# A change to a kernel

A Trainium2 kernel in Tile for eight cores. Each change is traced through the code before it is run; then its result is given, and at the end why.

## The inputs

From the reference program:

~~~python
D_MODEL = 1024
BATCH = 1
SEQ = 1024
DEPTH = 2
MIX_WIDTH = D_MODEL
ATT_WIDTH = MIX_WIDTH // 2
FOURIER_WIDTH = MIX_WIDTH - ATT_WIDTH
N_HEADS = 8
HEAD_DIM = ATT_WIDTH // (2 * N_HEADS)
V_HEAD_DIM = 2 * HEAD_DIM
N_FGROUPS = 4
FGROUP_DIM = FOURIER_WIDTH // N_FGROUPS
IN_COLS = 3 * ATT_WIDTH + FOURIER_WIDTH
D_FF = ((8 * D_MODEL + 3 * 256 - 1) // (3 * 256)) * 256
Q_BLOCK = 128
LN_EPS = 1e-5
SUBLN_EPS = 1e-5
ALPHA = (2.0 * DEPTH) ** 0.25
BETA = (8.0 * DEPTH) ** -0.25
LAMBDA_STD = 0.1
kernel_name = 'hymba_diffattn_fnet_deepnorm_encoder'
_drawn_inputs = setup_float32
def setup_float32(seed: int = 0) -> dict:
    key = jax.random.key(0)
    ks = jax.random.split(key, 16)
    f32 = jnp.float32
    nrm = lambda k, shape: jax.random.normal(k, shape, f32)
    return {
        'x': nrm(ks[0], (BATCH, SEQ, D_MODEL)),
        'ln_in_g': 1.0 + 0.01 * nrm(ks[1], (D_MODEL,)),
        'ln_in_b': 0.01 * nrm(ks[2], (D_MODEL,)),
        'w_in': nrm(ks[3], (DEPTH, D_MODEL, IN_COLS)) * D_MODEL ** -0.5,
        'lam_params': LAMBDA_STD * nrm(ks[4], (DEPTH, 4, HEAD_DIM)),
        'subln_g': 1.0 + 0.01 * nrm(ks[5], (DEPTH, V_HEAD_DIM)),
        'w_f': nrm(ks[6], (DEPTH, N_FGROUPS, FGROUP_DIM, FGROUP_DIM)) * FGROUP_DIM ** -0.5,
        'b_f': 0.01 * nrm(ks[7], (DEPTH, FOURIER_WIDTH)),
        'w_o': nrm(ks[8], (DEPTH, MIX_WIDTH, D_MODEL)) * (MIX_WIDTH ** -0.5 * BETA),
        'ln1_g': 1.0 + 0.01 * nrm(ks[9], (DEPTH, D_MODEL)),
        'ln1_b': 0.01 * nrm(ks[10], (DEPTH, D_MODEL)),
        'w_gu': nrm(ks[11], (DEPTH, D_MODEL, 2 * D_FF)) * D_MODEL ** -0.5,
        'w_down': nrm(ks[12], (DEPTH, D_FF, D_MODEL)) * (D_FF ** -0.5 * BETA),
        'ln2_g': 1.0 + 0.01 * nrm(ks[13], (DEPTH, D_MODEL)),
        'ln2_b': 0.01 * nrm(ks[14], (DEPTH, D_MODEL)),
    }
def setup_float32(seed=0):
    import zlib
    import numpy as np
    out = dict(_drawn_inputs(seed))
    spreads = {}
    factors = {'ln_in_g': 4.741,
     'ln_in_b': 2.824,
     'lam_params': 4.736,
     'subln_g': 35.763,
     'b_f': 33.919,
     'ln1_g': 3.685,
     'ln1_b': 3.479,
     'ln2_g': 3.815,
     'ln2_b': 3.603}
    for name, (base, spread) in spreads.items():
        noise = np.random.default_rng([zlib.crc32(name.encode()), seed]).standard_normal(out[name].shape)
        drawn = base * np.exp(spread * noise) if base else spread * noise
        out[name] = __import__('jax').numpy.asarray(drawn.astype(out[name].dtype))
    for name, factor in factors.items():
        out[name] = (out[name] * factor).astype(out[name].dtype)
    return out
def setup_inputs():
    return {k: jnp.asarray(v).astype(jnp.bfloat16) for k, v in setup_float32(0).items()}
~~~

## The kernel

This version passes the check below.

~~~python
import math
import numpy as np
import concourse.bass as bass
from concourse import mybir
BF = mybir.dt.bfloat16
H = mybir.dt.float16
F = mybir.dt.float32
FR = mybir.dt.float32r
AF = mybir.ActivationFunctionType
OP = mybir.AluOpType
AX = mybir.AxisListType
GROUPS = [list(range(8))]
ALPHA = (2.0 * 2) ** 0.25
EPS = 1e-5
NB = 12
def input_shard_spec():
    eight = ("core_a", "core_b", "hbm")
    return {
        "x": (None, eight, None),
        "w_f": (None, ("core_a", "core_b"), None, "hbm"),
        "b_f": (None, eight),
    }
def _tables():
    n = np.arange(1024)
    tt = np.arange(512).reshape(256, 2).T.reshape(512)
    ang = 2 * np.pi * ((np.outer(n[:512], tt)) % 1024) / 1024
    cs = np.stack([np.cos(ang) / 32, np.sin(ang) / 32])
    cs = cs.reshape(2, 4, 128, 512).transpose(2, 0, 1, 3).reshape(128, 2 * 4 * 512)
    m = np.arange(128)
    ang = 2 * np.pi * ((np.outer(m, m)) % 128) / 128
    cc = np.stack([np.cos(ang), np.sin(ang)]).transpose(1, 0, 2).reshape(128, 256) / math.sqrt(128)
    alt = np.where(n % 2 == 0, 1.0, -1.0).reshape(8, 128).T / 32
    ident = np.eye(128)
    small = np.concatenate([cc, ident, alt], 1).astype(np.float16)
    slopes = 2.0 ** -np.arange(1, 9)
    aug = np.zeros((8, 3, 2, 1024), np.float32)
    for c in range(8):
        s = slopes[c]
        aug[c, 0, 0] = s * n
        aug[c, 0, 1] = 1
        aug[c, 1, 0] = -1
        aug[c, 1, 1] = s * n
        aug[c, 2, 0] = 1
        aug[c, 2, 1] = -s * n
    d = -2.0 * np.maximum(m[None, :] - m[:, None], 0)
    diag = np.stack([s * d for s in slopes]).astype(np.float16)
    return cs.astype(np.float16), small, aug, diag, ident.astype(np.float32)
def kernel(tc, ins, outs):
    nc = tc.nc
    V, S, G, T = nc.vector, nc.scalar, nc.gpsimd, nc.tensor
    cs_np, small_np, aug_np, diag_np, ident_np = _tables()
    cs_d = nc.inline_tensor(cs_np, name="cs_tab")
    small_d = nc.inline_tensor(small_np, name="small_tab")
    aug_d = nc.inline_tensor(aug_np, name="aug_tab")
    diag_d = nc.inline_tensor(diag_np, name="diag_tab")
    ident_d = nc.inline_tensor(ident_np, name="ident_tab")
    pid = nc.scalar.partition_id()
    from contextlib import ExitStack, contextmanager
    with ExitStack() as es:
        cp = es.enter_context(tc.sbuf_pool(name="const", bufs=1))
        wp = es.enter_context(tc.sbuf_pool(name="wring", bufs=NB))
        ap = es.enter_context(tc.sbuf_pool(name="acts", bufs=1))
        tp = es.enter_context(tc.sbuf_pool(name="tmp", bufs=3))
        pp = es.enter_context(tc.psum_pool(name="psc", bufs=1))
        cur = [None]
        def bank(pool, tag, bufs, dt=F, cols=512):
            return pool.tile([128, cols], dt, tag=tag, bufs=bufs, name="ps" + tag)
        def bA():
            return bank(cur[0], "A", 3)
        def bB():
            return bank(cur[0], "B", 3)
        def bS():
            return bank(cur[0], "S", 3, F, 1024)
        def bC():
            return bank(pp, "C", 2)
        def bCh():
            return bank(pp, "C", 2, H, 1024)
        def phase(name):
            @contextmanager
            def f():
                with tc.psum_pool(name=name, bufs=1) as p:
                    cur[0] = p
                    yield
                cur[0] = None
            return f()
        pieces = {}
        gate = [None]
        def gated(d):
            if gate[0] is not None:
                tc.add_manual_dep(d.ins, gate[0].ins.name, mybir.DependencyInfo(mybir.DependencyClass.Sync, mybir.DependencyReason.DATA), reason="gate")
            return d
        def dma(out, in_):
            return gated(nc.sync.dma_start(out=out, in_=in_))
        def wtile(key):
            t = wp.tile([128, 4096], BF, tag="w", name="w")
            pieces[key] = t
            return t
        def load_in(l, half, q):
            w = ins["w_in"][l].rearrange("(k p) n -> p k n", p=128)
            c0 = 1024 if half == "vu" else 0
            t = wtile((l, half, q))
            dma(out=t[:].rearrange("p (k n) -> p k n", k=4), in_=w[:, 4 * q:4 * q + 4, c0:c0 + 1024])
        def load_o(l):
            wa = ins["w_o"][l, 0:512].rearrange("(r p) n -> p r n", p=64)
            wf = ins["w_o"][l, 512:1024].rearrange("(r p) n -> p r n", p=64)
            for q in range(2):
                t = wtile((l, "o", q))
                tv = t[:].rearrange("p (k n) -> p k n", k=4)
                dma(out=tv[0:64], in_=wa[:, 4 * q:4 * q + 4, :])
                dma(out=tv[64:128], in_=wf[:, 4 * q:4 * q + 4, :])
        def load_ffn(l):
            wg = ins["w_gu"][l].rearrange("(k p) n -> p k n", p=128)
            wd = ins["w_down"][l].rearrange("(k p) n -> p k n", p=128)
            for i in range(6):
                for j in (2 * i, 2 * i + 1):
                    if j < 11:
                        t = wtile((l, "gu", j))
                        tv = t[:].rearrange("p (k n) -> p k n", k=8)
                        dma(out=tv[:, :, 0:256], in_=wg[:, :, 256 * j:256 * j + 256])
                        dma(out=tv[:, :, 256:512], in_=wg[:, :, 2816 + 256 * j:2816 + 256 * j + 256])
                t = wtile((l, "dn", i))
                n = min(4, 22 - 4 * i)
                dma(out=t[:, 0:n * 1024].rearrange("p (k n) -> p k n", k=n), in_=wd[:, 4 * i:4 * i + n, :])
        bc = {}
        bcsrc = {"in_g": ins["ln_in_g"][:], "in_b": ins["ln_in_b"][:]}
        for l in range(2):
            for n in ("ln1_g", "ln1_b", "ln2_g", "ln2_b"):
                bcsrc[f"{n}{l}"] = ins[n][l]
        def load_bc(*keys):
            for key in keys:
                t = ap.tile([128, 1024], BF, tag="bc", bufs=4, name="bc")
                dma(out=t[:], in_=bcsrc[key].unsqueeze(0).to_broadcast([128, 1024]))
                bc[key] = t
        xt = cp.tile([128, 1024], BF, name="xt")
        nc.sync.dma_start(out=xt[:], in_=ins["x"][0])
        load_bc("in_g", "in_b")
        load_in(0, "qk", 0)
        ident32 = cp.tile([128, 128], F, name="ident32")
        nc.scalar.dma_start(out=ident32[:], in_=ident_d[:, :])
        QK3 = cp.tile([128, 3, 1024], FR, name="QK3")
        Q, KL, KR = QK3[:, 0, :], QK3[:, 1, :], QK3[:, 2, :]
        for b in (32, 96):
            nc.scalar.dma_start(out=QK3[b:b + 2].bitcast(F), in_=aug_d[bass.ds(pid, 1)].rearrange("o i r n -> (o r) i n"))
        load_in(0, "qk", 1)
        D = cp.tile([128, 128], H, name="D")
        nc.scalar.dma_start(out=D[:], in_=diag_d[bass.ds(pid, 1)].rearrange("o r n -> (o r) n"))
        load_in(0, "vu", 0)
        load_in(0, "vu", 1)
        small = cp.tile([128, 392], H, name="small")
        nc.sync.dma_start(out=small[:], in_=small_d[:, :])
        lamt = cp.tile([128, 256], BF, name="lamt")
        nc.sync.dma_start(out=lamt[:], in_=ins["lam_params"].rearrange("l a d -> (l a d)").unsqueeze(0).to_broadcast([128, 256]))
        wf_sb = cp.tile([128, 2, 64], BF, name="wf_sb")
        nc.sync.dma_start(out=wf_sb[:], in_=ins["w_f"].rearrange("l o c d -> c (l o) d"))
        prow = cp.tile([32, 128], BF, name="prow")
        G.memset(prow[:], 0.0)
        nc.sync.dma_start(out=prow[0:2, 0:64], in_=ins["subln_g"][:, :])
        nc.sync.dma_start(out=prow[0:2, 64:128], in_=ins["b_f"][:, :])
        nc.sync.dma_start(out=prow[2:4, 0:64], in_=ins["b_f"][:, :])
        CS = cp.tile([128, 2, 4, 512], H, name="CS")
        ident16 = small[:, 256:384]
        cch = small[:, 0:256].rearrange("p (a c) -> p a c", a=2)
        alt = small[:, 384:392]
        nhalf = cp.tile([128, 8], F, name="nhalf")
        G.memset(nhalf[:], -0.5)
        aident = cp.tile([128, 128], F, name="aident")
        G.tensor_scalar(out=aident[:], in0=ident32[:], scalar1=ALPHA, scalar2=None, op0=OP.mult)
        v_sb = cp.tile([128, 8, 64], H, name="v_sb")
        u_sb = cp.tile([128, 8, 128], H, name="u_sb")
        mixR = cp.tile([128, 8, 128], H, name="mixR")
        qsc = cp.tile([128, 1], F, name="qsc")
        V.memset(qsc[0:64, :], 32.0 ** -0.5)
        V.memset(qsc[64:128, :], 1.0)
        HALF = (slice(0, 512), slice(512, 1024))
        def ln_begin(zh, g):
            st = tp.tile([128, 2, 6], F, name="st")
            for i in range(2):
                V.bn_stats(out=st[:, i, :], in_=zh[i])
            mv = tp.tile([128, 2], F, name="mv")
            V.bn_aggr(out=mv[:], in_=st[:])
            ve = tp.tile([128, 1], F, name="ve")
            V.tensor_scalar(out=ve[:], in0=mv[:, 1:2], scalar1=EPS, scalar2=None, op0=OP.add)
            rs = tp.tile([128, 1], F, name="rs")
            G.tensor_tensor(out=rs[:], in0=ve[:], in1=nhalf[:, 0:1], op=OP.pow)
            A = ap.tile([128, 1024], F, name="A")
            for i in range(2):
                V.scalar_tensor_tensor(out=A[:, HALF[i]], in0=zh[i], scalar=mv[:, 0:1], in1=bc[g][:, HALF[i]], op0=OP.subtract, op1=OP.mult)
            return A, rs
        def ln_end(out, A, rs, b, i):
            V.scalar_tensor_tensor(out=out[:, HALF[i]], in0=A[:, HALF[i]], scalar=rs[:], in1=bc[b][:, HALF[i]], op0=OP.mult, op1=OP.add)
        def to_inproj(zh, g, b):
            A, rs = ln_begin(zh, g)
            hres = ap.tile([128, 1024], F, tag="hres", bufs=2, name="hres")
            hi = ap.tile([128, 8, 128], H, name="hi")
            lo = ap.tile([128, 8, 128], H, name="lo")
            pss = []
            for i in range(2):
                ln_end(hres, A, rs, b, i)
                ps = bB()
                pss.append(ps)
                for k in range(4):
                    kt = 4 * i + k
                    T.transpose(ps[:, 128 * k:128 * k + 128], hres[:, 128 * kt:128 * kt + 128], ident32[:])
                S.activation(hi[:, 4 * i:4 * i + 4, :].rearrange("p k r -> p (k r)"), ps[:], AF.Copy)
            for i in range(2):
                V.tensor_tensor(
                    out=lo[:, 4 * i:4 * i + 4, :].rearrange("p k r -> p (k r)"),
                    in0=pss[i][:],
                    in1=hi[:, 4 * i:4 * i + 4, :].rearrange("p k r -> p (k r)"),
                    op=OP.subtract,
                )
            return hi, lo, hres
        def inproj(l, hi, lo):
            qk = ap.tile([128, 8, 128], FR, name="qk")
            banks = [bA(), bA()]
            for half in range(2):
                w = pieces[(l, "qk", half)][:].rearrange("p (k n) -> p k n", k=4)
                for x, src in enumerate((hi, lo)):
                    for s in range(8):
                        p = banks[s // 4]
                        o = 128 * (s % 4)
                        for k in range(4):
                            for side in range(2):
                                T.matmul(
                                    p[64 * side:64 * side + 64, o:o + 128],
                                    lhsT=w[:, k, 512 * side + 64 * s:512 * side + 64 * s + 64],
                                    rhs=src[:, 4 * half + k, :],
                                    start=(half == 0 and x == 0 and s % 4 == 0 and k == 0),
                                    stop=(half == 1 and x == 1 and s % 4 == 3 and k == 3),
                                    skip_group_check=True,
                                )
            S.activation(qk[:, 0:4, :].rearrange("p s r -> p (s r)"), banks[0][:], AF.Copy, scale=qsc[:])
            V.tensor_scalar(out=qk[:, 4:8, :].rearrange("p s r -> p (s r)"), in0=banks[1][:], scalar1=qsc[:], scalar2=None, op0=OP.mult)
            pat = "R p S f -> S p R f"
            v3 = lambda t, b: t[b:b + 32, :].rearrange("p (r f) -> p r f", r=8)
            with tc.collective(replica_groups=GROUPS, shared_outs=[v_sb[:], u_sb[:], QK3[:]], sems=3) as cc:
                n = [0, 0]
                for m, dst, p0 in ((0, Q, 0), (0, KL, 64), (1, KR, 64)):
                    for c in range(2):
                        n[m] += cc.remote_dma_broadcast_einops(v3(dst, 64 * c), qk[p0 + 32 * c:p0 + 32 * c + 32], remote_sem=cc.sems[m], rearrange=pat)
                trig = cc.last_trigger
                if l == 0:
                    gate[0] = trig
                    for a in range(2):
                        dma(out=CS[:, a].rearrange("p k n -> p (k n)"), in_=cs_d[:, 2048 * a:2048 * a + 2048])
                    gate[0] = None
                pv, pu = bB(), bB()
                for kt in range(8):
                    w = pieces[(l, "vu", kt // 4)][:].rearrange("p (k n) -> p k n", k=4)
                    for i, p in enumerate((pv, pu)):
                        T.matmul(p[:], lhsT=hi[:, kt, :], rhs=w[:, kt % 4, 512 * i:512 * i + 512], start=kt == 0, stop=kt == 7)
                vs = ap.tile([128, 8, 64], H, name="vs")
                us = ap.tile([128, 8, 128], H, name="us")
                usv = us[:].rearrange("p (g h) c -> p g h c", h=2)
                puv = pu[:].rearrange("p (g c) -> p g c", g=4)
                S.activation(usv[:, :, 0, :], puv, AF.Copy)
                V.tensor_copy(vs[:], pv[:].rearrange("p (s d) -> p s d", s=8))
                G.tensor_copy(usv[:, :, 1, :], usv[:, :, 0, :])
                cc.wait_inc(cc.sems[0], n[0], acquire=[QK3[:, 0:2]])
                m = cc.remote_dma_broadcast_einops(v_sb[:], vs[:], remote_sem=cc.sems[2], rearrange=pat)
                m += cc.remote_dma_broadcast_einops(u_sb[:], us[:], remote_sem=cc.sems[2], rearrange=pat)
                trig = cc.last_trigger
                cc.wait_inc(cc.sems[1], n[1], acquire=[QK3[:, 2:3]])
                cc.wait_inc(cc.sems[2], m, acquire=[v_sb[:], u_sb[:]])
            return trig
        def fourier_weights(l):
            ab = ap.tile([128, 2, 128], H, tag="ab", bufs=2, name="ab")
            ps = bC()
            for i in range(2):
                T.matmul(ps[:, 64 * i:64 * i + 64], lhsT=cch[:, i, :], rhs=wf_sb[:, l, :], start=True, stop=True)
            for i in range(2):
                V.tensor_copy(ab[:, 0, 64 * i:64 * i + 64], ps[:, 0:64])
                V.tensor_scalar(out=ab[:, 1, 64 * i:64 * i + 64], in0=ps[:, 64:128], scalar1=2.0 * i - 1, scalar2=None, op0=OP.mult)
            return ab
        def attention(l, ab, mixT):
            st = {}
            def fourier_g():
                uf = ap.tile([128, 2, 4, 128], H, name="uf")
                V.tensor_tensor(out=uf[:, 0], in0=u_sb[:, 0:4, :], in1=u_sb[:, 4:8, :], op=OP.add)
                V.tensor_tensor(out=uf[:, 1], in0=u_sb[:, 0:4, :], in1=u_sb[:, 4:8, :], op=OP.subtract)
                g = ap.tile([128, 2, 512], H, name="g")
                g5 = tp.tile([128, 1], H, name="g5")
                for a in range(2):
                    pg = bC()
                    for e in range(2):
                        for kt in range(4):
                            o = 256 * e
                            T.matmul(pg[:, o:o + 256], lhsT=uf[:, e, kt, :], rhs=CS[:, a, kt, 256 * e:256 * e + 256], start=e == 0 and kt == 0, stop=e == 1 and kt == 3, skip_group_check=True)
                    if a == 0:
                        S.activation(g[:, a, :], pg[:], AF.Copy)
                    else:
                        V.tensor_copy(g[:, a, :], pg[:])
                p5 = bC()
                for kt in range(4):
                    T.matmul(p5[:, 0:1], lhsT=uf[:, 0, kt, :], rhs=alt[:, kt:kt + 1], start=kt == 0, stop=kt == 3)
                V.tensor_copy(g5[:], p5[:, 0:1])
                st["g"] = g, g5, p5
            def fourier_y():
                g, g5, p6 = st["g"]
                py = bC()
                for a in range(2):
                    T.matmul(py[:], lhsT=ab[:, a, :], rhs=g[:, a, :], start=a == 0, stop=a == 1)
                T.matmul(p6[:, 1:2], lhsT=ab[:, 0, :], rhs=g5[:], start=True, stop=True)
                b0, b1 = pT[0:64, 2 + l:3 + l], pT[64:128, l:l + 1]
                m = mixT[64:128].rearrange("p s r -> p (s r)")
                S.activation(m[:, 0:512].rearrange("p (j e) -> p e j", e=2), py[0:64, :].rearrange("p (e j) -> p e j", e=2), AF.Identity, bias=b0)
                V.tensor_scalar(out=m[:, 1022:512:-2], in0=py[64:128, 1:256], scalar1=b1, scalar2=None, op0=OP.add)
                V.tensor_scalar(out=m[:, 1023:512:-2], in0=py[64:128, 256:512], scalar1=b1, scalar2=None, op0=OP.add)
                S.activation(m[:, 512:513], p6[64:128, 1:2], AF.Identity, bias=b1)
            def scores(t):
                bs = [bS(), bS()]
                q = slice(128 * t, 128 * t + 128)
                for c in range(2):
                    T.matmul(bs[c][:, q], lhsT=ident16, rhs=D[:], start=True, stop=False, skip_group_check=True)
                for h in range(2):
                    lo_, hi_, mid = 512 * h, 512 * h + 512, 128 * t + 128
                    seg = []
                    if mid > lo_:
                        seg.append((KL, lo_, min(hi_, mid)))
                    if mid < hi_:
                        seg.append((KR, max(lo_, mid), hi_))
                    for i, (kk, a, b) in enumerate(seg):
                        for c in range(2):
                            T.matmul(
                                bs[c][:, a:b],
                                lhsT=Q[64 * c:64 * c + 34, q],
                                rhs=kk[64 * c:64 * c + 34, a:b],
                                start=i == 0 and t // 4 != h,
                                stop=i == len(seg) - 1,
                                skip_group_check=True,
                            )
                st["s", t] = bs
            def soft(t, c):
                if c == 0:
                    st["p", t] = ap.tile([128, 2, 1024], H, tag="P", bufs=3, name="P")
                    st["nm", t] = tp.tile([128, 2], F, name="nm")
                    st["l", t] = tp.tile([128, 2], F, name="l")
                bs, nm, ls = st["s", t], st["nm", t], st["l", t]
                V.tensor_reduce(out=nm[:, c:c + 1], in_=bs[c][:], axis=AX.X, op=OP.max, negate=True)
                S.activation(st["p", t][:, c, :], bs[c][:], AF.Exp, bias=nm[:, c:c + 1], accum_out=ls[:, c:c + 1])
            def coef(t, c):
                ls = st["l", t]
                dg = tp.tile([128, 128], H, name=f"dg{c}")
                if c == 0:
                    G.tensor_scalar(out=dg[:], in0=ident16, scalar1=ls[:, 0:1], scalar2=neglam[:, l:l + 1], op0=OP.mult, op1=OP.mult)
                    st["dg", t] = [None, dg]
                    return
                G.tensor_scalar(out=dg[:], in0=ident16, scalar1=ls[:, 1:2], scalar2=None, op0=OP.mult)
                st["dg", t][0] = dg
                p = tp.tile([128, 1], F, name="lp")
                G.tensor_scalar(out=p[:], in0=ls[:, 0:1], scalar1=ls[:, 1:2], scalar2=None, op0=OP.mult)
                e = tp.tile([128, 1], F, name="e")
                G.tensor_scalar(out=e[:], in0=p[:], scalar1=p[:], scalar2=EPS, op0=OP.mult, op1=OP.mult)
                st["e", t] = e
            def at(t, half):
                if half == 0:
                    st["a", t] = ap.tile([128, 8, 128], H, tag="AT", bufs=2, name="AT")
                P = st["p", t]
                ps = bC()
                for k in range(4):
                    kt = 4 * half + k
                    for c in range(2):
                        T.matmul(ps[:, 128 * k:128 * k + 128], lhsT=P[:, c, 128 * kt:128 * kt + 128], rhs=st["dg", t][c][:], start=k == 0 and c == 0, stop=k == 3 and c == 1, skip_group_check=True)
                out = st["a", t][:, 4 * half:4 * half + 4, :].rearrange("p k q -> p (k q)")
                if half == 0:
                    S.activation(out, ps[:], AF.Copy)
                else:
                    V.tensor_copy(out, ps[:])
            def pv(t):
                ps = bC()
                for kt in range(8):
                    T.matmul(ps[:, 0:64], lhsT=st["a", t][:, kt, :], rhs=v_sb[:, kt, :], start=kt == 0, stop=kt == 7)
                o = tp.tile([128, 64], F, name="o")
                S.activation(o[:], ps[:, 0:64], AF.Copy)
                ss = tp.tile([128, 1], F, name="ss")
                junk = tp.tile([128, 64], F, name="junk")
                S.activation(junk[:], ps[:, 0:64], AF.Square, accum_out=ss[:])
                ve = tp.tile([128, 1], F, name="ve2")
                G.tensor_scalar(out=ve[:], in0=ss[:], scalar1=1.0 / 64, scalar2=st["e", t][:], op0=OP.mult, op1=OP.add)
                rs = tp.tile([128, 1], F, name="rs2")
                G.tensor_tensor(out=rs[:], in0=ve[:], in1=nhalf[:, 0:1], op=OP.pow)
                if t % 2 == 1:
                    st["on", t // 2] = tp.tile([128, 2, 64], H, name="on")
                G.tensor_scalar(out=st["on", t // 2][:, t % 2, :], in0=o[:], scalar1=rs[:], scalar2=None, op0=OP.mult)
            def oT(j):
                ps = bCh()
                for t in range(2):
                    T.transpose(ps[0:64, 128 * t:128 * t + 128], st["on", j][:, t, :], ident16)
                S.activation(mixT[0:64, 2 * j:2 * j + 2, :].rearrange("p s r -> p (s r)"), ps[0:64, 0:256], AF.Copy, scale=gsub[:, l:l + 1])
            E = mybir.EngineType
            with tc.manual_schedule(engines={E.PE, E.Activation, E.DVE}):
                for n in range(11):
                    t = 7 - n
                    if n < 8:
                        scores(t)
                    if n == 3:
                        fourier_y()
                    if n >= 4 and n % 2 == 0:
                        oT(t // 2 + 2)
                    if 0 <= n - 2 < 8:
                        pv(t + 2)
                    if n < 8:
                        soft(t, 0)
                        coef(t, 0)
                    if 0 <= n - 1 < 8:
                        at(t + 1, 0)
                    if n < 8:
                        soft(t, 1)
                        coef(t, 1)
                    if 0 <= n - 1 < 8:
                        at(t + 1, 1)
                    if n == 2:
                        fourier_g()
        def oproj(l, hres, mixT):
            pat = "R p S f -> S p R f"
            zb = [bB(), bB()]
            for half in range(2):
                T.matmul(zb[half][:], lhsT=aident[:], rhs=hres[:, HALF[half]], start=True, stop=False)
            with tc.collective(replica_groups=GROUPS, shared_outs=[mixR[:]], sems=1) as cc:
                n = cc.remote_dma_broadcast_einops(mixR[64:128], mixT[64:128], remote_sem=cc.sems[0], rearrange=pat)
                n += cc.remote_dma_broadcast_einops(mixR[0:64], mixT[0:64], remote_sem=cc.sems[0], rearrange=pat)
                cc.wait_inc(cc.sems[0], n, acquire=[mixR[:]])
            for half in range(2):
                for r in range(8):
                    w = pieces[(l, "o", r // 4)][:].rearrange("p (k n) -> p k n", k=4)
                    T.matmul(zb[half][:], lhsT=mixR[:, r, :], rhs=w[:, r % 4, HALF[half]], start=False, stop=r == 7)
            return [z[:] for z in zb]
        def ffn(l, zh):
            A, rs = ln_begin(zh, f"ln1_g{l}")
            t16 = ap.tile([128, 1024], H, name="t16")
            h1T = ap.tile([128, 8, 128], H, name="h1T")
            for i in range(2):
                ln_end(t16, A, rs, f"ln1_b{l}", i)
                ps = bCh()
                for k in range(4):
                    kt = 4 * i + k
                    T.transpose(ps[:, 128 * k:128 * k + 128], t16[:, 128 * kt:128 * kt + 128], ident16)
                out = h1T[:, 4 * i:4 * i + 4, :].rearrange("p k r -> p (k r)")
                if i == 0:
                    S.activation(out, ps[:, 0:512], AF.Copy)
                else:
                    V.tensor_copy(out, ps[:, 0:512])
            hres = ap.tile([128, 1024], F, tag="hres", bufs=2, name="hres")
            for i in range(2):
                ln_end(hres, A, rs, f"ln1_b{l}", i)
            acc = [bB(), bB()]
            def gu(j):
                p = bA()
                w = pieces[(l, "gu", j)][:].rearrange("p (k n) -> p k n", k=8)
                for kt in range(8):
                    T.matmul(p[:], lhsT=h1T[:, kt, :], rhs=w[:, kt, :], start=kt == 0, stop=kt == 7)
                th = tp.tile([128, 256], F, name="th")
                S.activation(th[:], p[:, 0:256], AF.Tanh, scale=0.5)
                x1 = tp.tile([128, 256], F, name="x1")
                V.scalar_tensor_tensor(out=x1[:], in0=th[:], scalar=1.0, in1=p[:, 0:256], op0=OP.add, op1=OP.mult)
                act = tp.tile([128, 256], H, name="act")
                V.scalar_tensor_tensor(out=act[:], in0=x1[:], scalar=0.5, in1=p[:, 256:512], op0=OP.mult, op1=OP.mult)
                return act
            def tr(j):
                ps = bCh()
                for i in range(2):
                    T.transpose(ps[:, 128 * i:128 * i + 128], acts[j][:, 128 * i:128 * i + 128], ident16)
                aT = tp.tile([128, 256], H, name="aT")
                S.activation(aT[:], ps[:, 0:256], AF.Copy)
                aTs[j] = aT
            def down(j, halves=(0, 1)):
                for i in range(2):
                    kt = 2 * j + i
                    w = pieces[(l, "dn", kt // 4)][:].rearrange("p (k n) -> p k n", k=4)
                    for half in halves:
                        T.matmul(acc[half][:], lhsT=aTs[j][:, 128 * i:128 * i + 128], rhs=w[:, kt % 4, HALF[half]], start=kt == 0, stop=kt == 21)
            acts, aTs = {}, {}
            zs = ap.tile([128, 1024], F, tag="zs", bufs=1, name="zs")
            with tc.manual_schedule(engines={mybir.EngineType.PE}):
                for j in range(11):
                    acts[j] = gu(j)
                    if j >= 1:
                        tr(j - 1)
                    if 2 <= j < 10:
                        down(j - 2)
                down(8, (0,))
                down(9, (0,))
                tr(10)
                down(8, (1,))
                down(10, (0,))
                down(9, (1,))
                down(10, (1,))
            for i in range(2):
                V.scalar_tensor_tensor(out=zs[:, HALF[i]], in0=hres[:, HALF[i]], scalar=ALPHA, in1=acc[i][:], op0=OP.mult, op1=OP.add)
            return [zs[:, HALF[0]], zs[:, HALF[1]]]
        es2 = ExitStack()
        es2.enter_context(phase("pin"))
        hi, lo, hres = to_inproj([xt[:, HALF[0]], xt[:, HALF[1]]], "in_g", "in_b")
        for l in range(2):
            gate[0] = inproj(l, hi, lo)
            load_bc(f"ln1_g{l}", f"ln1_b{l}", f"ln2_g{l}", f"ln2_b{l}")
            load_o(l)
            load_ffn(l)
            gate[0] = None
            if l == 0:
                for half, q in (("qk", 0), ("qk", 1), ("vu", 0), ("vu", 1)):
                    load_in(1, half, q)
                prow32 = cp.tile([32, 128], F, name="prow32")
                G.tensor_copy(prow32[:], prow[:])
                pps = bC()
                T.transpose(pps[:, 0:32], prow32[:], ident32[0:32, 0:32])
                pT = cp.tile([128, 32], F, name="pT")
                V.tensor_copy(pT[:], pps[:, 0:32])
                lsum = cp.tile([128, 4], F, name="lsum")
                lprod = cp.tile([128, 4, 32], F, name="lprod")
                lv = lamt[:].rearrange("p (m k d) -> p m k d", m=4, k=2)
                V.tensor_tensor(out=lprod[:], in0=lv[:, :, 0, :], in1=lv[:, :, 1, :], op=OP.mult)
                V.tensor_reduce(out=lsum[:], in_=lprod[:], axis=AX.X, op=OP.add)
                lexp = cp.tile([128, 2, 2], F, name="lexp")
                S.activation(lexp[:].rearrange("p a b -> p (a b)"), lsum[:], AF.Exp)
                neglam = cp.tile([128, 2], F, name="neglam")
                V.tensor_tensor(out=neglam[:], in0=lexp[:, :, 1], in1=lexp[:, :, 0], op=OP.subtract)
                gsub = cp.tile([64, 2], F, name="gsub")
                for k in range(2):
                    li = 0.8 - 0.6 * math.exp(-0.3 * k)
                    V.tensor_scalar(out=neglam[:, k:k + 1], in0=neglam[:, k:k + 1], scalar1=-li, scalar2=None, op0=OP.add)
                    V.tensor_scalar(out=gsub[:, k:k + 1], in0=pT[0:64, k:k + 1], scalar1=1.0 - li, scalar2=None, op0=OP.mult)
                abs_ = [fourier_weights(k) for k in range(2)]
            mixT = ap.tile([128, 8, 128], H, name="mixT")
            es2.close()
            with phase("patt"):
                attention(l, abs_[l], mixT)
            es2.enter_context(phase("pmm"))
            zh = ffn(l, oproj(l, hres, mixT))
            if l == 0:
                hi, lo, hres = to_inproj(zh, "ln2_g0", "ln2_b0")
        A, rs = ln_begin(zh, "ln2_g1")
        es2.close()
        yo = ap.tile([128, 1024], BF, name="yo")
        ov = outs[0][0].rearrange("(r p) f -> p r f", p=128)
        evs = [wp.tile([128, 4096], BF, tag="w", name="w") for _ in range(2)]
        evs = [t[:].rearrange("p (r f) -> p r f", r=8) for t in evs]
        with tc.collective(replica_groups=GROUPS, shared_outs=evs, sems=2) as cc:
            for h in range(2):
                ln_end(yo, A, rs, "ln2_b1", h)
                n = cc.remote_dma_broadcast_einops(evs[h], yo[:, HALF[h]], remote_sem=cc.sems[h], repeat="R p f -> S p R f")
                cc.wait_inc(cc.sems[h], n, acquire=[evs[h]])
                nc.sync.dma_start(out=ov[:, :, HALF[h]], in_=evs[h])
~~~

## The check

Each version is built for the chip and then run in the instruction-level simulator with its race detector on. The run must end, and the outputs must be finite and agree with the reference within bounds. A version can fail by a data race, a semaphore race, a deadlock, NaN or inf, wrong values, a read of memory that it has not written, or a refusal by the build. The simulator fills memory that was never written with NaN and refuses most reads of bytes that still belong to an earlier tile. Tile gives a tile its slot at its first write; tiles of one tag take their slots in the order in which the code first writes them, while other ready work may be reordered; a deadlock over slots is found when the kernel is built. The race detector takes semaphore waits and drains, with what follows from them, as order. Queue order serves between TensorE's matmuls and transposes, except in the row-tile case below; on another engine it does not order a compute instruction's write after an earlier compute instruction's read, whatever the distance. It also counts as data races, when nothing orders them, two engines on one PSUM bank and 32-partition quadrant, reads included; two matmuls from different row tiles of one tiling mode into one bank and quadrant; and two Pool instructions in which different Q7 cores both read or both write the same 16 partitions, the cores being counted from each operand's start partition. A wait on an engine's compute instruction covers its earlier compute instructions. Most reads of SBUF or PSUM bytes last written under another tensor's name are refused, padding included.

## Change 1, to the kernel above

~~~diff
--- before.py
+++ after.py
@@ -108,19 +108,23 @@
                 tv = t[:].rearrange("p (k n) -> p k n", k=4)
                 dma(out=tv[0:64], in_=wa[:, 4 * q:4 * q + 4, :])
                 dma(out=tv[64:128], in_=wf[:, 4 * q:4 * q + 4, :])
-        def load_ffn(l):
+        def load_ffn(l, k0, k1):
+            seq = []
             wg = ins["w_gu"][l].rearrange("(k p) n -> p k n", p=128)
             wd = ins["w_down"][l].rearrange("(k p) n -> p k n", p=128)
-            for i in range(6):
-                for j in (2 * i, 2 * i + 1):
-                    if j < 11:
-                        t = wtile((l, "gu", j))
-                        tv = t[:].rearrange("p (k n) -> p k n", k=8)
-                        dma(out=tv[:, :, 0:256], in_=wg[:, :, 256 * j:256 * j + 256])
-                        dma(out=tv[:, :, 256:512], in_=wg[:, :, 2816 + 256 * j:2816 + 256 * j + 256])
+            def gu(j):
+                t = wtile((l, "gu", j))
+                tv = t[:].rearrange("p (k n) -> p k n", k=8)
+                dma(out=tv[:, :, 0:256], in_=wg[:, :, 256 * j:256 * j + 256])
+                dma(out=tv[:, :, 256:512], in_=wg[:, :, 2816 + 256 * j:2816 + 256 * j + 256])
+            def dn(i):
                 t = wtile((l, "dn", i))
                 n = min(4, 22 - 4 * i)
                 dma(out=t[:, 0:n * 1024].rearrange("p (k n) -> p k n", k=n), in_=wd[:, 4 * i:4 * i + n, :])
+            for i in range(6):
+                seq += [(gu, j) for j in (2 * i, 2 * i + 1) if j < 11] + [(dn, i)]
+            for f, i in seq[k0:k1]:
+                f(i)
         bc = {}
         bcsrc = {"in_g": ins["ln_in_g"][:], "in_b": ins["ln_in_b"][:]}
         for l in range(2):
@@ -274,44 +278,48 @@
             return ab
         def attention(l, ab, mixT):
             st = {}
-            def fourier_g():
-                uf = ap.tile([128, 2, 4, 128], H, name="uf")
-                V.tensor_tensor(out=uf[:, 0], in0=u_sb[:, 0:4, :], in1=u_sb[:, 4:8, :], op=OP.add)
-                V.tensor_tensor(out=uf[:, 1], in0=u_sb[:, 0:4, :], in1=u_sb[:, 4:8, :], op=OP.subtract)
-                g = ap.tile([128, 2, 512], H, name="g")
-                g5 = tp.tile([128, 1], H, name="g5")
-                for a in range(2):
-                    pg = bC()
-                    for e in range(2):
-                        for kt in range(4):
-                            o = 256 * e
-                            T.matmul(pg[:, o:o + 256], lhsT=uf[:, e, kt, :], rhs=CS[:, a, kt, 256 * e:256 * e + 256], start=e == 0 and kt == 0, stop=e == 1 and kt == 3, skip_group_check=True)
-                    if a == 0:
-                        S.activation(g[:, a, :], pg[:], AF.Copy)
-                    else:
-                        V.tensor_copy(g[:, a, :], pg[:])
+            def fourier_g(a):
+                if a == 0:
+                    uf = ap.tile([128, 2, 4, 128], H, name="uf")
+                    V.tensor_tensor(out=uf[:, 0], in0=u_sb[:, 0:4, :], in1=u_sb[:, 4:8, :], op=OP.add)
+                    V.tensor_tensor(out=uf[:, 1], in0=u_sb[:, 0:4, :], in1=u_sb[:, 4:8, :], op=OP.subtract)
+                    st["uf"] = uf
+                    st["g"] = ap.tile([128, 2, 512], H, name="g"), tp.tile([128, 1], H, name="g5")
+                uf = st["uf"]
+                g, g5 = st["g"]
+                pg = bS()
+                for e in range(2):
+                    for kt in range(4):
+                        o = 256 * e
+                        T.matmul(pg[:, o:o + 256], lhsT=uf[:, e, kt, :], rhs=CS[:, a, kt, 256 * e:256 * e + 256], start=e == 0 and kt == 0, stop=e == 1 and kt == 3, skip_group_check=True)
+                if a == 0:
+                    S.activation(g[:, a, :], pg[:, 0:512], AF.Copy)
+                    return
                 p5 = bC()
                 for kt in range(4):
                     T.matmul(p5[:, 0:1], lhsT=uf[:, 0, kt, :], rhs=alt[:, kt:kt + 1], start=kt == 0, stop=kt == 3)
+                V.tensor_copy(g[:, a, :], pg[:, 0:512])
                 V.tensor_copy(g5[:], p5[:, 0:1])
-                st["g"] = g, g5, p5
+                st["p5"] = p5
             def fourier_y():
-                g, g5, p6 = st["g"]
-                py = bC()
+                g, g5 = st["g"]
+                p6 = st["p5"]
+                py = bS()
                 for a in range(2):
-                    T.matmul(py[:], lhsT=ab[:, a, :], rhs=g[:, a, :], start=a == 0, stop=a == 1)
+                    T.matmul(py[:, 0:512], lhsT=ab[:, a, :], rhs=g[:, a, :], start=a == 0, stop=a == 1)
                 T.matmul(p6[:, 1:2], lhsT=ab[:, 0, :], rhs=g5[:], start=True, stop=True)
                 b0, b1 = pT[0:64, 2 + l:3 + l], pT[64:128, l:l + 1]
                 m = mixT[64:128].rearrange("p s r -> p (s r)")
-                S.activation(m[:, 0:512].rearrange("p (j e) -> p e j", e=2), py[0:64, :].rearrange("p (e j) -> p e j", e=2), AF.Identity, bias=b0)
+                S.activation(m[:, 0:512].rearrange("p (j e) -> p e j", e=2), py[0:64, 0:512].rearrange("p (e j) -> p e j", e=2), AF.Identity, bias=b0)
                 V.tensor_scalar(out=m[:, 1022:512:-2], in0=py[64:128, 1:256], scalar1=b1, scalar2=None, op0=OP.add)
                 V.tensor_scalar(out=m[:, 1023:512:-2], in0=py[64:128, 256:512], scalar1=b1, scalar2=None, op0=OP.add)
-                S.activation(m[:, 512:513], p6[64:128, 1:2], AF.Identity, bias=b1)
-            def scores(t):
-                bs = [bS(), bS()]
+                V.tensor_scalar(out=m[:, 512:513], in0=p6[64:128, 1:2], scalar1=b1, scalar2=None, op0=OP.add)
+            def scores(t, c):
+                ps = bS()
+                st["s", t, c] = ps
                 q = slice(128 * t, 128 * t + 128)
-                for c in range(2):
-                    T.matmul(bs[c][:, q], lhsT=ident16, rhs=D[:], start=True, stop=False, skip_group_check=True)
+                r = slice(64 * c, 64 * c + 34)
+                T.matmul(ps[:, q], lhsT=ident16, rhs=D[:], start=True, stop=False, skip_group_check=True)
                 for h in range(2):
                     lo_, hi_, mid = 512 * h, 512 * h + 512, 128 * t + 128
                     seg = []
@@ -320,24 +328,15 @@
                     if mid < hi_:
                         seg.append((KR, max(lo_, mid), hi_))
                     for i, (kk, a, b) in enumerate(seg):
-                        for c in range(2):
-                            T.matmul(
-                                bs[c][:, a:b],
-                                lhsT=Q[64 * c:64 * c + 34, q],
-                                rhs=kk[64 * c:64 * c + 34, a:b],
-                                start=i == 0 and t // 4 != h,
-                                stop=i == len(seg) - 1,
-                                skip_group_check=True,
-                            )
-                st["s", t] = bs
+                        T.matmul(ps[:, a:b], lhsT=Q[r, q], rhs=kk[r, a:b], start=i == 0 and t // 4 != h, stop=i == len(seg) - 1, skip_group_check=True)
             def soft(t, c):
                 if c == 0:
                     st["p", t] = ap.tile([128, 2, 1024], H, tag="P", bufs=3, name="P")
                     st["nm", t] = tp.tile([128, 2], F, name="nm")
                     st["l", t] = tp.tile([128, 2], F, name="l")
-                bs, nm, ls = st["s", t], st["nm", t], st["l", t]
-                V.tensor_reduce(out=nm[:, c:c + 1], in_=bs[c][:], axis=AX.X, op=OP.max, negate=True)
-                S.activation(st["p", t][:, c, :], bs[c][:], AF.Exp, bias=nm[:, c:c + 1], accum_out=ls[:, c:c + 1])
+                ps, nm, ls = st["s", t, c], st["nm", t], st["l", t]
+                V.tensor_reduce(out=nm[:, c:c + 1], in_=ps[:], axis=AX.X, op=OP.max, negate=True)
+                S.activation(st["p", t][:, c, :], ps[:], AF.Exp, bias=nm[:, c:c + 1], accum_out=ls[:, c:c + 1])
             def coef(t, c):
                 ls = st["l", t]
                 dg = tp.tile([128, 128], H, name=f"dg{c}")
@@ -371,7 +370,7 @@
                 for kt in range(8):
                     T.matmul(ps[:, 0:64], lhsT=st["a", t][:, kt, :], rhs=v_sb[:, kt, :], start=kt == 0, stop=kt == 7)
                 o = tp.tile([128, 64], F, name="o")
-                S.activation(o[:], ps[:, 0:64], AF.Copy)
+                V.tensor_copy(o[:], ps[:, 0:64])
                 ss = tp.tile([128, 1], F, name="ss")
                 junk = tp.tile([128, 64], F, name="junk")
                 S.activation(junk[:], ps[:, 0:64], AF.Square, accum_out=ss[:])
@@ -389,19 +388,17 @@
                 S.activation(mixT[0:64, 2 * j:2 * j + 2, :].rearrange("p s r -> p (s r)"), ps[0:64, 0:256], AF.Copy, scale=gsub[:, l:l + 1])
             E = mybir.EngineType
             with tc.manual_schedule(engines={E.PE, E.Activation, E.DVE}):
-                for n in range(11):
+                scores(7, 0)
+                scores(7, 1)
+                for n in range(10):
                     t = 7 - n
-                    if n < 8:
-                        scores(t)
-                    if n == 3:
-                        fourier_y()
-                    if n >= 4 and n % 2 == 0:
-                        oT(t // 2 + 2)
                     if 0 <= n - 2 < 8:
                         pv(t + 2)
                     if n < 8:
                         soft(t, 0)
                         coef(t, 0)
+                    if n < 7:
+                        scores(t - 1, 0)
                     if 0 <= n - 1 < 8:
                         at(t + 1, 0)
                     if n < 8:
@@ -409,8 +406,16 @@
                         coef(t, 1)
                     if 0 <= n - 1 < 8:
                         at(t + 1, 1)
-                    if n == 2:
-                        fourier_g()
+                    if n < 7:
+                        scores(t - 1, 1)
+                    if n in (5, 7, 9):
+                        oT((t + 4) // 2)
+                    if n == 7:
+                        fourier_g(0)
+                        fourier_g(1)
+                    if n == 8:
+                        fourier_y()
+                oT(0)
         def oproj(l, hres, mixT):
             pat = "R p S f -> S p R f"
             zb = [bB(), bB()]
@@ -419,12 +424,13 @@
             with tc.collective(replica_groups=GROUPS, shared_outs=[mixR[:]], sems=1) as cc:
                 n = cc.remote_dma_broadcast_einops(mixR[64:128], mixT[64:128], remote_sem=cc.sems[0], rearrange=pat)
                 n += cc.remote_dma_broadcast_einops(mixR[0:64], mixT[0:64], remote_sem=cc.sems[0], rearrange=pat)
+                trig = cc.last_trigger
                 cc.wait_inc(cc.sems[0], n, acquire=[mixR[:]])
             for half in range(2):
                 for r in range(8):
                     w = pieces[(l, "o", r // 4)][:].rearrange("p (k n) -> p k n", k=4)
                     T.matmul(zb[half][:], lhsT=mixR[:, r, :], rhs=w[:, r % 4, HALF[half]], start=False, stop=r == 7)
-            return [z[:] for z in zb]
+            return [z[:] for z in zb], trig
         def ffn(l, zh):
             A, rs = ln_begin(zh, f"ln1_g{l}")
             t16 = ap.tile([128, 1024], H, name="t16")
@@ -495,11 +501,9 @@
             gate[0] = inproj(l, hi, lo)
             load_bc(f"ln1_g{l}", f"ln1_b{l}", f"ln2_g{l}", f"ln2_b{l}")
             load_o(l)
-            load_ffn(l)
+            load_ffn(l, 0, 7)
             gate[0] = None
             if l == 0:
-                for half, q in (("qk", 0), ("qk", 1), ("vu", 0), ("vu", 1)):
-                    load_in(1, half, q)
                 prow32 = cp.tile([32, 128], F, name="prow32")
                 G.tensor_copy(prow32[:], prow[:])
                 pps = bC()
@@ -526,7 +530,13 @@
             with phase("patt"):
                 attention(l, abs_[l], mixT)
             es2.enter_context(phase("pmm"))
-            zh = ffn(l, oproj(l, hres, mixT))
+            zh, gate[0] = oproj(l, hres, mixT)
+            load_ffn(l, 7, 17)
+            if l == 0:
+                for half, q in (("qk", 0), ("qk", 1), ("vu", 0), ("vu", 1)):
+                    load_in(1, half, q)
+            gate[0] = None
+            zh = ffn(l, zh)
             if l == 0:
                 hi, lo, hres = to_inproj(zh, "ln2_g0", "ln2_b0")
         A, rs = ln_begin(zh, "ln2_g1")
~~~

### Trace

**Step 1, the hunks.**
- `load_ffn(l, k0, k1)`: builds 17 entries of tag "w" (`NB=12`) and loads a slice of them.
- `fourier_g(a)`/`fourier_y`: `pg` and `py` move from tag "C" (2 banks) to tag "S" (3 tiles of 1024 fp32). `p5` stays in "C". The column-512 result moves from ScalarE to VectorE.
- `scores(t, c)`: one "S" tile per call, state key `("s", t, c)`.
- `soft`: reads the new key.
- `pv`: the copy to `o` moves to VectorE; the square stays on ScalarE.
- Attention loop: 10 trips, scores one trip ahead, Fourier work at n=7 and n=8.
- `oproj`: also returns `trig`.
- Main loop: loads 0–6 before attention; 7–16 and layer 1's `load_in` after `oproj`, gated on its trigger.

**Step 2, PSUM space.** In "patt", "S" takes 3 × 4096 B = 6 banks and "C" takes 2, 8 in all. `pg[:, o:o + 256]` ends at column 512 and `py[:, 0:512]` fills one bank, so no matmul crosses a bank. The reads are `pg[:, 0:512]`, `py[0:64, 0:512]` and `py[64:128, 1:512]`, all written. The unwritten half is never read.

**Step 3, accumulation flags in `scores`.** For t=7 the identity matmul starts bank 1. h=0 has one KL segment with `start` true (7//4=1≠0). h=1 has KL 512–1024 with start false: it adds over columns 896–1024 and overwrites the rest, whose bits are clear. For t=3, h=0 adds KL 0–512 after the diagonal start, and h=1 starts KR. For t=0, h=0 has KL 0–128 and KR 128–512 without start, and h=1 starts KR. Each column gets its terms once.

**Step 4, row tiles.** `Q[r, q]` starts at row 0 or 64. Can two row tiles meet in one bank? Each c has its own "S" tile. A slot passes on only after its tile's Exp has read it, and Exp waits for those matmuls, so semaphores stand between.

**Step 5, "S" slots in the manual order.** (7,0), (7,1) and (6,0) fill the three. (6,1) needs `exp(7,0)`, which comes earlier in n=0. In n=1, (5,0) needs `exp(7,1)` and (5,1) needs `exp(6,0)`. In n=6, (0,0) and (0,1) come last. In n=7, `pg0` needs (1,1)'s Exp of n=6, `pg1` needs (0,0)'s, and `py` needs (0,1)'s; all precede in ScalarE's order. No cycle.

**Step 6, "C" slots near the end.** PE order from n=7: pv(2), at(1,0), at(1,1), oT(2), p5; then in n=8 pv(1), at(0,0), at(0,1), and fourier_y's write to `p6[:, 1:2]`. Thus `p5` holds a slot while three other "C" tiles come and go. Do two slots suffice? Slots come from a free pool, so the other slot serves all three:
- pv(1) needs oT(2)'s ScalarE copy.
- at(0,0) needs `V.tensor_copy(o...)` and the Square. The VectorE copy comes after the g and g5 copies, which need only matmuls already ahead of pv(1).
- at(0,1) needs at(0,0)'s ScalarE copy.
- pv(0) then follows at(0,1)'s VectorE copy.

A strict rotation would instead give at(0,0) the slot of `p5`, whose last matmul is later on PE: a deadlock. The free-pool allocation closes this, though it is the tightest place.

**Step 7, engines sharing a bank.** In `pv`, VectorE and ScalarE now both read `ps[:, 0:64]` with no data dependence. The Trainium skill's PSUM page says read with read collides in the same bank and quadrant. Does anything order them? Tile's bank tracker serializes any same-bank pair of two engines within a tensor, which supplies the wait. Both engines place this pair in the same traced order, so it makes no cycle. `py` is read by ScalarE on partitions 0–63 and by VectorE on 64–127, different quadrants. `p5` is read by VectorE, written by PE at column 1 and read by VectorE again, all one tensor under tracked dependences. The new start clears bits, not data; column 0 is also already copied.

**Step 8, operands.** `V.tensor_scalar(out=m[:, 512:513], in0=p6[64:128, 1:2], scalar1=b1)` has one PSUM input, an fp32 SBUF scalar starting at partition 64, and an SBUF fp16 output at 64. Legal. Columns 0–511, 512, and 513–1023 cover `mixT[64:128]`: 1022 down by −2 to 514 is 255 values, and 1023 down to 513 is 256.

**Step 9, other tiles across trips.** pv(7) runs at n=2 and pv(0) at n=9; at(7) at n=1 and at(0) at n=8. oT(3), oT(2), oT(1) run at n=5, 7, 9, and oT(0) after the loop, each after both of its pv calls. "on" has 3 buffers: the fourth, first written at n=8, needs oT(3) of n=5. "AT" has 2, and pv(t+2) precedes at(t+1,0). `e` has 3: pv(t+2) reads before coef(t,1) makes the next. `uf`, `g`, `g5` are set at a=0 and used at a=1 and n=8.

**Step 10, the weight ring.** Layer 0 numbers: in 0–3, o 4–5, first seven 6–12, gu5…dn5 13–22, next in 23–26. Number 12 (gu4) needs one of the input weights, consumed by `inproj`. 16 and 17 at worst need 4 and 5, consumed by `oproj`. 18 needs 6 (gu0, read at j=0). 20 at worst needs 8 (dn0, read through down(1) at j=3). 26 at worst needs 14 (dn2, through down(5)). Each release needs only earlier loads. Layer 1 goes on with 27–45: 35 needs 23, consumed by its `inproj`. All 17 entries are loaded (7 + 10), and `load_in(1)` is traced before `inproj(1)`.

**Step 11, the gate.** Could a load held by `oproj`'s trigger be needed to reach that trigger? The trigger needs `mixT`, hence attention, which reads no ring tile; the o pieces were loaded under the earlier gate. `trig` is taken before `wait_inc`, with the semaphore counts unchanged. `gate[0] = None` is set before `ffn`.

**Step 12, weighing.** No fault was found. The riskiest access is the paired read of `ps` in `pv`, closed by the bank tracker; next is `p5` held across three "C" tiles, closed by free-pool slots. The forecast is a pass, with a deadlock over "C" the main remaining risk.

Verdict before the run: it passes the check (chance of passing: 80 in 100).

### Result

The version passed the check.

## Why change 1 passed

A near version read memory that it had not written, or went out of bounds:

~~~text
concourse.bass_interp.WorkerFailure: Worker process crashed during simulation: 1 (exit code 1)
Worker 1 raised RuntimeError: Attempt to read data for sbuf tensor mixT_556 (id: 60) accessed memory that's uninitialized
~~~

From that version to this one:

~~~diff
--- before.py
+++ after.py
@@ -410,5 +410,5 @@
                         scores(t - 1, 1)
                     if n in (5, 7, 9):
-                        oT((t + 3) // 2)
+                        oT((t + 4) // 2)
                     if n == 7:
                         fourier_g(0)
~~~

The place where it could most easily have broken is the renumbered transpose call. `oT(j)` alone writes `mixT[0:64, 2 * j:2 * j + 2, :]`, and `oproj` broadcasts all of `mixT[0:64]`, so each j from 0 to 3 must run.

With `oT((t + 4) // 2)` and t = 7 - n, trips 5, 7 and 9 have t = 2, 0 and -2 and give j = 3, 2, 1. The `oT(0)` after the loop completes the eight slices. Each call also finds its inputs: `pv(6)` ran at n=3, `pv(4)` at n=5, `pv(2)` at n=7, `pv(0)` at n=9.

The near version's `oT((t + 3) // 2)` gives j = 2, 1, 0, and then `oT(0)` again. `oT(3)` never runs, so `mixT[0:64, 6:8, :]` stays unwritten. Its message names `mixT_556` as uninitialized; it does not print the reader, but the broadcast in `oproj` is the only code that reads `mixT[0:64]`. Its source tiles do exist at those trips, so no missing Python key stopped it earlier.

The deciding rule comes from the check's statement and that message: most reads of bytes never written are refused, this one included. The Fourier half, the same in the near version and this one, fills `mixT[64:128]` over columns 0 to 1023.

On a chip. No chip run of this version is shown, and a pass in the simulator leaves that open.

The trace in hindsight. Step 9 decided the case: it places oT(3), oT(2) and oT(1) at n=5, 7 and 9 and oT(0) after the loop, which recounts correctly. It checks these calls against their `pv` inputs, but never says that the four fill `mixT[0:64]`; step 8 does that sum only for `mixT[64:128]`.

The pass settles, for the build and the checker, two doubts: `p5` held across three "C" tiles (step 6) makes no deadlock, and the two readers of `ps` in `pv` (step 7) are not reported as a bank conflict.

To carry over. When calls that each write a slice of a buffer are moved to other loop trips, evaluate the index at every trip and check that the slices together cover what the later broadcast reads, as well as that each call's inputs exist.
